# A change to a kernel

A Trainium2 kernel in raw Bass. Each change is traced through the code before it is run; then its result is given, and at the end why.

## The inputs

From the reference program:

~~~python
D_MODEL = 1024
BATCH = 1
SEQ = 1024
DEPTH = 1
DEC_BATCH = 8
DEC_SEQ = 1
PAST_LEN = 2048
PAGE_SIZE = 128
HEAD_DIM = 64
GLA_HEADS = 4
GLA_LOWRANK = 16
GLA_TAU = 16.0
GLA_CHUNK = 64
NSA_HEADS = 8
NSA_KV_HEADS = 2
NSA_GROUP = NSA_HEADS // NSA_KV_HEADS
CMP_BLOCK = 32
CMP_STRIDE = 16
CMP_HIDDEN = 64
SEL_BLOCK = 64
SEL_RATIO = SEL_BLOCK // CMP_STRIDE
SEL_TOPK = 16
WINDOW = 512
NSA_QBLOCK = 128
FORCE_SCORE = 1.0e4
MLSTM_HEADS = 4
MLSTM_CHUNK = 64
CONV_WIDTH = 4
D_FF = 4 * D_MODEL
EPS = 1e-6
GLA_W = GLA_HEADS * HEAD_DIM
NSA_W = NSA_HEADS * HEAD_DIM
KV_W = NSA_KV_HEADS * HEAD_DIM
MLSTM_W = MLSTM_HEADS * HEAD_DIM
MIX_W = GLA_W + NSA_W + MLSTM_W
IN_SPLITS = (GLA_W, GLA_W, GLA_W, GLA_W, GLA_LOWRANK,
             NSA_W, KV_W, KV_W, KV_W, KV_W, KV_W, KV_W, 3 * NSA_HEADS,
             MLSTM_W, MLSTM_W, MLSTM_HEADS, MLSTM_HEADS, MLSTM_W)
IN_W = sum(IN_SPLITS)
kernel_name = 'hybrid_gla_nsa_mlstm_step'
~~~

The reference program's inputs, by name, type and shape:

~~~text
x_prompt: float32 [1, 1024, 1024]
x_sample: float32 [8, 1, 1024]
cache_nsa_kv: float32 [1, 160, 128, 4, 2, 64]
cache_nsa_win: float32 [1, 8, 512, 2, 2, 64]
state_gla: float32 [1, 8, 4, 64, 64]
state_mlstm_c: float32 [1, 8, 4, 64, 64]
state_mlstm_n: float32 [1, 8, 4, 64]
state_mlstm_m: float32 [1, 8, 4]
state_mlstm_conv: float32 [1, 8, 3, 256]
page_table: int32 [8, 16]
norm1_g: float32 [1, 1024]
w_in: float32 [1, 1024, 3120]
gla_a_w: float32 [1, 16, 256]
gla_a_b: float32 [1, 256]
gla_norm_g: float32 [1, 64]
nsa_qk_g: float32 [1, 4, 64]
nsa_gate_b: float32 [1, 24]
cmp_pe: float32 [1, 2, 32, 64]
cmp_w1: float32 [1, 2, 32, 64, 64]
cmp_b1: float32 [1, 2, 64]
cmp_w2: float32 [1, 2, 64, 64]
cmp_b2: float32 [1, 2, 64]
ml_conv_w: float32 [1, 4, 256]
ml_conv_b: float32 [1, 256]
ml_wq: float32 [1, 4, 64, 64]
ml_wk: float32 [1, 4, 64, 64]
ml_gate_b: float32 [1, 2, 4]
ml_norm_g: float32 [1, 64]
ml_skip: float32 [1, 256]
w_out: float32 [1, 1024, 1024]
norm2_g: float32 [1, 1024]
w_up: float32 [1, 1024, 4096]
w_down: float32 [1, 4096, 1024]
~~~

## The kernel

This version passes the check below. Parts that the changes do not touch are left out, as marked.

~~~python
import concourse.bass as bass
from concourse import mybir
from contextlib import ExitStack
F32 = mybir.dt.float32
F32R = mybir.dt.float32r
U32 = mybir.dt.uint32
I32 = mybir.dt.int32
ACT = mybir.ActivationFunctionType
ALU = mybir.AluOpType
AX = mybir.AxisListType
ds = bass.ds
P = 128
D = 1024
T = 1024
NS = 8
TT = T + NS
# ... lines 17 to 33 left out
    def sem(name):
        held.append(nc.alloc_semaphore(f"{stage}_{name}"))
        return held[-1]
# ... lines 37 to 42 left out
        last = nc.tensor.matmul(out, wL, mH, start=False, stop=(k == n - 1))
# ... lines 44 to 48 left out
NCH = T // CH
NB = T // 16 - 1
# ... lines 51 to 57 left out
def project_and_prepare(nc, io, keep):
    x_p = io["x_prompt"].rearrange("b t d -> (b t) d")
    x_s = io["x_sample"].rearrange("b t d -> (b t) d")
    w_in = io["w_in"].rearrange("l d n -> (l d) n").rearrange("(k p) n -> p k n", p=P)
    xTd = io["xT"].rearrange("(k p) t -> p k t", p=P)
    zT, zS = io["zT"], io["zS"]
    ident, ones, eps, hold = keep["ident"], keep["ones"], keep["eps"], keep["hold"]
# ... lines 65 to 73 left out
    with ExitStack() as ctx:
        sb = lambda n, s, d=F32: ctx.enter_context(nc.sbuf_tensor(n, s, d))
        sem = semaphores(nc, ctx, "project")
# ... lines 77 to 87 left out
        gbias, ngb, b1 = sb("gbias", [4, 2]), sb("ngb", [P, 1])[32:56, :], sb("b1", [64, 2])
        peT = sb("peT", [P, 64])
        hi, hid, sg = (sb(n, [64, 2, 2, 64]) for n in ("hi", "hid", "sg"))
        ksq, krt = sb("ksq", [64, 2, 64]), sb("krt", [64, 2, 64])
        A, B, C, V, E = (hold[:, at:at + n] for at, n in ((HOLD_A, 6912), (HOLD_B, 2080), (HOLD_C, 2048), (HOLD_D, 4096), (HOLD_E, 4128)))
# ... lines 93 to 106 left out
        w1 = V[:, :].rearrange("p (s a r b e) -> p s a r b e", s=2, a=2, r=8, b=2)
        Z = [ctx.enter_context(nc.psum_tensor(f"pz{i}", [P, 512], F32)) for i in range(3)]
        L = [ctx.enter_context(nc.psum_tensor(f"pl{i}", [P, 512], F32)) for i in range(3)]
# ... lines 110 to 123 left out
        cb_done, cb_ready, hid_done, hi_copied, hid_ready, act_sig, act_ready = (
            sem(n) for n in ("cb_done", "cb_ready", "hid_done", "hi_copied", "hid_ready", "act_sig", "act_ready"))
# ... lines 126 to 132 left out
        with nc.Block() as block:
            @block.gpsimd
            def _(pool):
                nc.gpsimd.memset(ident[:, :], 0.0).then_inc(const_ready, 1)
                nc.gpsimd.memset(ones[:, :], 1.0)
                nc.gpsimd.memset(eps[:, :], EPS).then_inc(const_ready, 1)
# ... lines 139 to 162 left out
            def _(sp):
                def load_weights(s):
                    sp.wait_ge(wL_ready, s)
                    sp.dma_start(raw[:, :, :], w_in[:, :, COLUMNS[s]:COLUMNS[s] + P]).then_inc(raw_in, 16)
# ... lines 167 to 177 left out
                for at, n, to in GATES:
                    sp.dma_start(raw[:, :, to:to + n], w_in[:, :, at:at + n]).then_inc(raw_in, 16)
# ... lines 180 to 194 left out
                sp.dma_start(gbias[:, :], io["ml_gate_b"].rearrange("l k h -> h (l k)")).then_inc(small_in, 16)
# ... lines 196 to 238 left out
                sp.dma_start(io["w1S"][:, :], V[:, :]).then_inc(out_done, 16)
# ... lines 240 to 280 left out
            def _(pe):
# ... lines 282 to 426 left out
                pe.wait_ge(hid_ready, 1)
# ... lines 428 to 442 left out
                nc.tensor.matmul(L[2][0:64, 0:2 * NB], w2[:, 0, :], hid[:, 0, :, 0:NB], start=True, stop=True).then_inc(kc_done, 1)
# ... lines 444 to 510 left out
            def _(act):
# ... lines 512 to 529 left out
                def high_rows(t):
# ... lines 531 to 534 left out
                    nc.scalar.activation(rstd[:, t * P:t * P + n], SUM[:, 0:n], ACT.Sqrt,
                                         scale=1.0 / D, bias=eps[:, :]).then_inc(rms_ready, 1)
# ... lines 537 to 582 left out
                def roots(n):
                    for third in range(NT):
                        act.wait_ge(ssq_done, 3 * n + third + 1)
                        nc.scalar.activation(qt[:, n % 2, cols[third]], L[third][:, 0:TC], ACT.Sqrt,
                                             scale=1.0 / HD, bias=eps[:, :]).then_inc(rt_ready, 1)
# ... lines 588 to 629 left out
                nc.scalar.activation(R[64:68, :], fc, ACT.Exp).then_inc(rows_ready, 1)
                nc.scalar.activation(R[96:100, :], mm[:, 1:1 + T], ACT.Exp, scale=-1.0).then_inc(rows_ready, 1)
# ... lines 632 to 647 left out
                for slot in range(2):
                    act.wait_ge(hid_ready, slot + 1)
# ... lines 650 to 656 left out
                kv = L[2][0:64, 0:2 * NB].rearrange("p (h n) -> p h n", h=2)
                nc.scalar.activation(kcmp[:, :, 0:NB], kv, ACT.Identity, bias=b2[:, 0:1]).then_inc(kc_copied, 1)
                nc.scalar.activation(ksq[:, :, 0:NB], kv, ACT.Square, bias=b2[:, 0:1]).then_inc(kc_copied, 1)
# ... lines 660 to 663 left out
                nc.scalar.activation(krt[:, :, 0:NB], L[1][0:64, 0:2 * NB].rearrange("p (h n) -> p h n", h=2), ACT.Sqrt,
                                     scale=1.0 / HD, bias=eps[0:64, :]).then_inc(krt_ready, 1)
# ... lines 666 to 715 left out
            def _(dve):
# ... lines 717 to 799 left out
                def hidden_sum(slot):
# ... lines 801 to 803 left out
                    last.then_inc(hid_ready, 1)
# ... lines 805 to 956 left out
FULL, WIN, CMP = 1, 2, 0
# ... lines 958 to 971 left out
        self.freed, self.bank = [], []
        last_user = [-1] * 4
        ring = 0
        for u, (i, kv, heads) in enumerate(self.units):
# ... lines 976 to 998 left out
        self.by_act = [sum(1 for g in range(n) if g % 2 == 0) for n in range(len(self.groups) + 1)]
# ... lines 1000 to 1017 left out
def load_decode(sp, io, at, loaded):
    q2, ksn, kwn, v_new, gates, gbias, pages = (at[k] for k in ("q2", "ksn", "kwn", "v_new", "gates", "gbias", "pages"))
    for p in range(NPAGE):
        sp.dma_start(pages[p * 8:p * 8 + 8, :], io["page_table"][:, p:p + 1].rearrange("s a -> a s").broadcast_to([8, NS])).then_inc(loaded, 16)
    for h in range(2):
        rows = slice(h * 64, h * 64 + 64)
        sp.dma_start(q2[rows, :, :], io["qkT"][h * 256:h * 256 + 256, T:TT].rearrange("(g d) s -> d g s", d=64)).then_inc(loaded, 16)
# ... lines 1025 to 1030 left out
    for s in range(NS):
        sp.dma_start(gates[8 * s:8 * s + 8, :], io["zS"][s, NG:NG + 24].rearrange("(r b) -> r b", b=3)).then_inc(loaded, 16)
        sp.dma_start(gbias[8 * s:8 * s + 8, :], io["nsa_gate_b"][0, :].rearrange("(r b) -> r b", b=3)).then_inc(loaded, 16)
def attend_prompt(nc, io, keep, at_dec):
# ... lines 1035 to 1037 left out
    with ExitStack() as ctx:
        sb = lambda n, s, d=F32: ctx.enter_context(nc.sbuf_tensor(n, s, d))
        sem = semaphores(nc, ctx, "attend")
# ... lines 1041 to 1057 left out
        S = ctx.enter_context(nc.psum_tensor("pS", [P, 4 * 512], F32))
# ... lines 1059 to 1069 left out
        def tile_of(u):
            i, kv, heads = sched.units[u]
            return 2 * i + kv
        def weights_at(u, h, branch, c=0):
            i, kv, heads = sched.units[u]
            return ((h - heads[0]) * (TILES(i, FULL) + TILES(i, WIN)) + (0 if branch == FULL else TILES(i, FULL)) + c) * P
        with nc.Block() as block:
            @block.gpsimd
            def _(pool):
# ... lines 1079 to 1106 left out
                def scale_sliding(s):
                    u, branch, heads = sched.steps[s]
                    i, kv, _ = sched.units[u]
# ... lines 1110 to 1127 left out
            def _(sp):
# ... lines 1129 to 1132 left out
                keys = io["qkT"][4 * P:6 * P, 0:T].rearrange("(n d) t -> d n t", d=64)
                for part, cols in enumerate((slice(0, 2 * P), slice(2 * P, T))):
                    for at in (0, 64):
                        sp.dma_start(kraw[at:at + 64, :, cols], keys[:, :, cols]).then_inc(k_in[part], 16)
# ... lines 1137 to 1146 left out
            def _(pe):
                pe.wait_ge(masks_r, 1)
                pe.wait_ge(c_split, 1)
                def score(s):
                    u, branch, heads = sched.steps[s]
                    i, kv, _ = sched.units[u]
# ... lines 1153 to 1173 left out
                    keys = kv if branch == FULL else kv + 2
# ... lines 1175 to 1197 left out
                def turn(n):
                    u, kind, pair = sched.groups[n]
                    i, kv, heads = sched.units[u]
# ... lines 1201 to 1207 left out
                    if n >= 2:
                        by_act, by_dve = sched.copied(n - 1)
                        pe.wait_ge(copied_a if n % 2 == 0 else copied_v, by_act if n % 2 == 0 else by_dve)
# ... lines 1211 to 1222 left out
                def weigh(n):
                    u, kind, pair = sched.groups[n]
                    i, kv, heads = sched.units[u]
                    by_act, by_dve = sched.copied(n + 1)
                    pe.wait_ge(copied_a if n % 2 == 0 else copied_v, by_act if n % 2 == 0 else by_dve)
# ... lines 1228 to 1265 left out
            def _(act):
# ... lines 1267 to 1284 left out
                def exponentials(s):
                    u, branch, heads = sched.steps[s]
                    i, kv, _ = sched.units[u]
                    act.wait_ge(nm_ready, s + 1)
                    bank = S[:, sched.bank[s] * 512:]
                    if branch == CMP:
# ... lines 1291 to 1293 left out
                        for h in range(4):
                            last = nc.scalar.activation(pc[t % 2][:, h, :], bank[:, h * P:(h + 1) * P], ACT.Exp, bias=nm[:, s % 4, h:h + 1],
# ... lines 1296 to 1301 left out
                    for k, h in enumerate(heads):
                        at = weights_at(u, h, branch)
                        last = nc.scalar.activation(pm[:, u % 2, at:at + w], bank[:, k * w:(k + 1) * w], ACT.Exp, bias=nm[:, s % 4, k:k + 1],
# ... lines 1305 to 1313 left out
                def copy_out(t):
                    i, kv = t // 2, t % 2
# ... lines 1316 to 1320 left out
                    nc.scalar.activation(oT[:, kv * 2:kv * 2 + 2, i * P:(i + 1) * P],
# ... lines 1322 to 1345 left out
            def _(dve):
# ... lines 1347 to 1349 left out
                def low_first_keys():
                    cols = slice(0, 2 * P)
# ... lines 1352 to 1362 left out
                def row_max(s):
                    u, branch, heads = sched.steps[s]
                    i, kv, _ = sched.units[u]
# ... lines 1366 to 1375 left out
                def scale_head(s):
                    u, branch, heads = sched.steps[s]
                    i, kv, _ = sched.units[u]
                    dve.wait_ge(p_ready, s + 1)
                    if branch == CMP:
# ... lines 1381 to 1385 left out
                        for h in range(4):
                            gate = (kv * 4 + h) * 3 + CMP
# ... lines 1388 to 1391 left out
                    own = slice(heads[0], heads[-1] + 1)
# ... lines 1393 to 1395 left out
                    for h in heads:
                        at, gate = weights_at(u, h, FULL), (kv * 4 + h) * 3 + FULL
# ... lines 1398 to 1438 left out
L = 2048
# ... lines 1440 to 1444 left out
def gla_and_gather(nc, io, keep, at):
    ident, vnat, decay, onat = (keep[k] for k in ("ident", "v_nat", "decay", "onat"))
    q2, gbias, qbd, q64, gates, rows_of, of_rows, idx, sTa, hid, G = (
        at[k] for k in ("q2", "gbias", "qbd", "q64", "gates", "rows_of", "of_rows", "idx", "sTa", "hid", "G"))
    zT = io["zT"]
    cache = io["cache_nsa_kv"].rearrange("l n (g r) k h d -> (l n g) (r k h d)", r=8)
    with ExitStack() as ctx:
        sb = lambda n, s, d=F32: ctx.enter_context(nc.sbuf_tensor(n, s, d))
        sem = semaphores(nc, ctx, "gla")
        spare = keep["rows_nat"][:, :, :].rearrange("p i c -> p (i c)")
        dd = [spare[:, n * HP * 9 * P:(n + 1) * HP * 9 * P].rearrange("p (k l t) -> p k l t", k=HP, l=9) for n in range(2)]
        kd = [spare[:, 2 * HP * 9 * P:2 * HP * 9 * P + HP * 8 * P].rearrange("p (k l t) -> p k l t", k=HP, l=8), sb("kd1", [P, HP, 8, P])]
        zq = sb("zq", [P, 2, 4, P])
        eb = sb("eb", [P, 2, HP])
# ... lines 1459 to 1465 stand in the diff
        tr = keep["hs"][:, :, :, :].rearrange("p i h e -> p (i h e)")[:, 0:4 * 512].rearrange("p (a b) -> p a b", a=4)
        sc = ctx.enter_context(nc.psum_tensor("prs", [P, 1024], F32))
        ps = [ctx.enter_context(nc.psum_tensor(f"pr{i}", [P, 512], F32)) for i in range(6)]
# ... lines 1469 to 1488 stand in the diff
            sem("kt_done"), sem("kt_copied"), sem("og_done"), sem("og_copied"), sem("dl_done"), sem("g_updated"))
        with nc.Block() as block:
            @block.sync
            def _(sp):
# ... lines 1493 to 1502 stand in the diff
                        load_z(s + 1)
                    for half in range(2):
                        sp.wait_ge(gathered[half], 16 * (s + 1))
                        sp.dma_start(io["vS"][s, :, half * 8:half * 8 + 8, :].rearrange("p r (h d) -> p r h d", h=2),
                                     kv[half][:, :, 3, :, :]).then_inc(v_stored[half], 16)
# ... lines 1508 to 1510 left out
            def _(pool):
                def gather(s, half):
                    if s:
                        pool.wait_ge(f_done, NFILL * (s - 1) + 6 * half + 6)
                        pool.wait_ge(v_stored[half], 16 * s)
                    nc.gpsimd.indirect_dma_start(out=rows[:, half, :], out_offset=None, in_=cache,
                                                 in_offset=bass.IndirectOffsetOnAxis(ap=idx[:, half, s:s + 1].bitcast(U32), axis=0)
                                                 ).then_inc(gathered[half], 16)
                def keys(c):
                    pool.wait_ge(factors, c + 1)
                    pool.wait_ge(z_in[c % 2], 16 * (c // 2 + 1))
                    if c >= 2:
                        pool.wait_ge(og_done, c - 1)
                    nc.gpsimd.tensor_tensor(kd[c % 2][:, :, :, :], zq[:, c % 2, 2:4, :].unsqueeze(2).broadcast_to([P, HP, 8, P]),
                                            dd[c % 2][:, :, 0:8, :], ALU.mult).then_inc(keyed, 1)
                gather(0, 0)
                gather(0, 1)
                nc.gpsimd.memset(qbd[:, :, :], 0.0)
                nc.gpsimd.memset(rows_of[:, :], 1.0)
                nc.gpsimd.memset(of_rows[:, :], 1.0)
# ... lines 1531 to 1536 stand in the diff
                nc.gpsimd.affine_select(out=of_rows[:, :], in_=of_rows[:, :], compare_op=ALU.is_ge, fill=0.0,
                                        base=0, pattern=[[1, NR]], channel_multiplier=-4)
                nc.gpsimd.affine_select(out=lvl[:, 7, :].bitcast(I32), in_=lvl[:, 7, :].bitcast(I32), compare_op=ALU.is_equal, fill=0,
                                        base=0, pattern=[[1, P]], channel_multiplier=-1)
# ... lines 1541 to 1544 left out
                last.then_inc(masked, 1)
                pool.wait_ge(masked, 1)
                nc.gpsimd.affine_select(out=rows_of[:, :], in_=rows_of[:, :], compare_op=ALU.is_ge, fill=0.0,
                                        base=3, pattern=[[4, 16]], channel_multiplier=-1)
                nc.gpsimd.affine_select(out=of_rows[:, :], in_=of_rows[:, :], compare_op=ALU.is_ge, fill=0.0,
                                        base=3, pattern=[[-1, NR]], channel_multiplier=4)
                for l in range(NL):
# ... lines 1552 to 1554 left out
                    last = nc.gpsimd.affine_select(out=v, in_=v, compare_op=ALU.is_gt, fill=0,
                                                   base=half, pattern=[[2 * half, nb], [0, half]], channel_multiplier=-1)
                last.then_inc(masked, 1)
                pool.wait_ge(masked, 2)
                for l in range(NL):
                    half = 1 << l
                    v = lvl[:, l, :].bitcast(I32).rearrange("p (b h c) -> p b h c", h=2, c=half)[:, :, 1, :]
                    nb = P // (2 * half)
# ... lines 1563 to 1573 stand in the diff
                    half, f = n // 6, n % 6
                    if f == 0:
                        pe.wait_ge(gathered[half], 16 * (s + 1))
                    if NFILL * s + n >= 2:
# ... lines 1578 to 1614 stand in the diff
                        pe.wait_ge(sc_used, 8 * c + l)
                    for hp in range(HP):
                        for side in range(2):
                            rws = slice(side * 64, side * 64 + 64)
                            k, q = ((zq[rws, c % 2, 2 + hp, :], zq[rws, c % 2, hp, :]) if l == NL else
                                    (kd[c % 2][rws, hp, l, :], dd[c % 2][rws, hp, l, :]))
                            last = nc.tensor.matmul(side_sc[:, side, hp, :], k, q, start=True, stop=True)
                    last.then_inc(sc_done, 1)
# ... lines 1623 to 1629 left out
                def keys_by_values(c):
                    pe.wait_ge(kt_copied, c + 1)
                    for hp in range(HP):
                        last = nc.tensor.matmul(dl[:, hp * P:(hp + 1) * P], kn[:, hp, :], vnat[:, c, hp * P:(hp + 1) * P],
                                                start=True, stop=True)
# ... lines 1635 to 1640 stand in the diff
                    for h in range(4):
                        nc.tensor.matmul(og[:, h * 64:(h + 1) * 64], pT[:, h % 2, h // 2, :], vnat[:, c, h * 64:(h + 1) * 64], start=(h == 0), stop=False)
                    for hp in range(HP):
# ... lines 1644 to 1671 stand in the diff
                    if done >= 4:
                        act.wait_ge(f_used, done - 3)
                    nc.scalar.activation(tr[:, n % 4, :], TP[n % 2][:, :], ACT.Copy).then_inc(copied_a, 1)
# ... lines 1675 to 1682 stand in the diff
                def decays(c):
                    nc.scalar.drain()
                    nc.scalar.activation(dd[c % 2][:, :, :, :], dd[c % 2][:, :, :, :], ACT.Exp, scale=-1.0 / 16.0).then_inc(factors, 1)
                sizes(0)
                decays(0)
                for it in range(NCH + 1):
                    for n in range(NFILL if it < NCH else 6):
                        if n in by_act and it < NCH:
                            copy_fill(it, n)
                        if n == 0 and it:
                            copy_hidden(it - 1)
# ... lines 1694 to 1706 stand in the diff
                    b = decay[:, :, c * P:(c + 1) * P]
                    for l in levels:
                        if l < NL:
                            half = 1 << l
                            nb = P // (2 * half)
                            blocks = b.rearrange("p k (b w) -> p k b w", w=2 * half)
                            last = nc.vector.tensor_tensor(dd[c % 2][:, :, l, :].rearrange("p k (b w) -> p k b w", w=2 * half), blocks,
                                                           blocks[:, :, :, half - 1:half].broadcast_to([P, HP, nb, 2 * half]), ALU.subtract)
                        elif l == KEND:
                            last = nc.vector.tensor_tensor(dd[c % 2][:, :, KEND, :], b, b[:, :, P - 1:P].broadcast_to([P, HP, P]), ALU.subtract)
                        else:
                            last = nc.vector.tensor_copy(dd[c % 2][:, :, QIN, :], b)
                    return last
                def queries(c):
                    q = zq[:, c % 2, 0:2, :]
                    dve.wait_ge(z_in[c % 2], 16 * (c // 2 + 1))
                    nc.vector.tensor_scalar(q, q, HD ** -0.5, None, ALU.mult)
                    dve.wait_ge(factors, c + 1)
                    nc.vector.tensor_copy(eb[:, c % 2, :].unsqueeze(2), dd[c % 2][:, :, QIN, P - 1:P])
                    nc.vector.drain()
                    dve.wait_ge(keyed, c + 1)
                    nc.vector.tensor_tensor(dd[c % 2][:, :, QIN, :], q, dd[c % 2][:, :, QIN, :], ALU.mult)
                    nc.vector.tensor_tensor(dd[c % 2][:, :, 0:NL, :], q.unsqueeze(2).broadcast_to([P, HP, NL, P]), dd[c % 2][:, :, 0:NL, :],
                                            ALU.mult).then_inc(queried, 1)
                def merge(c, l):
                    nc.vector.drain()
                    if l == 0 and c:
                        dve.wait_ge(og_done, c)
                    if l == 0 and c == 0:
                        dve.wait_ge(setup, 1)
                    dve.wait_ge(sc_done, 8 * c + l + 1)
                    nc.vector.tensor_copy(carry[0:1, 0:1], eb[0:1, 0, 0:1])
                    nc.vector.copy_predicated(pT[:, :, :, :], lvl[:, l, :].unsqueeze(1).unsqueeze(1).broadcast_to([P, 2, HP, P]),
                                              side_sc).then_inc(sc_used, 1)
                def update(c):
                    dve.wait_ge(og_done, c + 1)
                    dve.wait_ge(dl_done, c + 1)
                    for h in range(4):
                        rws = slice((h % 2) * 64, (h % 2) * 64 + 64)
                        last = nc.vector.scalar_tensor_tensor(out=G[rws, h // 2, rws], in0=G[rws, h // 2, rws],
                                                              scalar=eb[rws, c % 2, h // 2:h // 2 + 1], in1=dl[rws, h * 64:h * 64 + 64],
                                                              op0=ALU.mult, op1=ALU.add)
                    last.then_inc(g_updated, 1)
                def copy_fill(s, n):
                    done = NFILL * s + n
                    dve.wait_ge(f_done, done + 1)
                    if done >= 4:
                        dve.wait_ge(f_used, done - 3)
                    nc.vector.tensor_copy(tr[:, n % 4, :], TP[n % 2][:, :]).then_inc(copied_v, 1)
                def add_hidden(s):
                    dve.wait_ge(hid_copied, s + 1)
                    for h in range(2):
# ... lines 1759 to 1792 stand in the diff
    hold = keep["hold"]
    wide = lambda n: hold[:, STEP_AT + n * HP * NS * 65:STEP_AT + (n + 1) * HP * NS * 65].rearrange("p (k s e) -> p k s e", k=HP, s=NS)
    return {
        "vb": wide(0), "vm": wide(1), "Cs": wide(2), "Gs": wide(3)[:, :, :, 0:64],
# ... lines 1797 to 1804 left out
def load_steps(sp, io, at, loads):
# ... lines 1806 to 1811 left out
    for h in range(4):
        rws, hp = slice((h % 2) * 64, (h % 2) * 64 + 64), h // 2
# ... lines 1814 to 1825 left out
def constants_of_steps(nc, pool, keep, at, laid):
# ... lines 1827 to 1839 left out
    nc.gpsimd.affine_select(out=own4[:, :, :], in_=own4[:, :, :], compare_op=ALU.is_ge, fill=0.0,
                            base=0, pattern=[[-32, 4], [-4, 8]], channel_multiplier=1)
    for j in range(4):
        nc.gpsimd.tensor_copy(qp[:, :, :].rearrange("p (a j) c -> p a j c", j=4)[:, :, j, j * 8:j * 8 + 8],
                              at["qbd"][:, :, :].rearrange("p (a j) c -> p a j c", j=4)[:, :, j, :])
    for h in range(2):
        nc.gpsimd.drain()
        rws = slice(h * 64, h * 64 + 64)
# ... lines 1848 to 1852 left out
        last = nc.gpsimd.tensor_copy(b2k[rws, :], b2[:, 0:1])
    last.then_inc(laid, 1)
    pool.wait_ge(laid, 2)
    nc.gpsimd.affine_select(out=own4[:, :, :], in_=own4[:, :, :], compare_op=ALU.is_ge, fill=0.0,
# ... lines 1857 to 1861 left out
def mlstm_prompt(nc, io, keep, at):
    ident, vnat, mqk, mknat, R, RN, hs = (keep[k] for k in ("ident", "v_nat", "mqk", "mk_nat", "rows", "rows_cols", "hs"))
    with ExitStack() as ctx:
        sb = lambda n, s, d=F32: ctx.enter_context(nc.sbuf_tensor(n, s, d))
        sem = semaphores(nc, ctx, "mlstm")
# ... lines 1867 to 1880 left out
        setup, masks_r, wc_done, wc_ready, pw_done, w_ready, st_done, p_ready, kw_ready = (
            sem(n) for n in ("setup", "masks_r", "wc_done", "wc_ready", "pw_done", "w_ready", "st_done", "p_ready", "kw_ready"))
        pa_done, pd_done, num_done, c_updated, h_ready, step_in, laid, v_ready, gates_high, gates_ready = (
            sem(n) for n in ("pa_done", "pd_done", "num_done", "c_updated", "h_ready", "step_in", "laid", "v_ready", "gates_high", "gates_ready"))
        with nc.Block() as block:
            @block.sync
            def _(sp):
                load_steps(sp, io, at, step_in)
                for h in range(4):
                    rws, cols = slice((h % 2) * 64, (h % 2) * 64 + 64), slice((h % 2) * 64, (h % 2) * 64 + 64)
# ... lines 1891 to 1893 left out
            def _(pool):
# ... lines 1895 to 1898 left out
                nc.gpsimd.affine_select(out=sel127[:, :], in_=sel127[:, :], compare_op=ALU.not_equal, fill=1.0,
                                        base=-(P - 1), pattern=[[0, P]], channel_multiplier=1).then_inc(setup, 1)
                nc.gpsimd.affine_select(out=spread, in_=spread, compare_op=ALU.not_equal, fill=1.0,
                                        base=0, pattern=[[-1, 4], [0, P]], channel_multiplier=1)
                nc.gpsimd.drain()
                nc.gpsimd.affine_select(out=spread, in_=spread, compare_op=ALU.not_equal, fill=1.0,
                                        base=-32, pattern=[[-1, 4], [0, P]], channel_multiplier=1).then_inc(setup, 1)
                nc.gpsimd.affine_select(out=maskT, in_=maskT, compare_op=ALU.is_ge, fill=-BIG,
                                        base=0, pattern=[[0, 4], [1, P]], channel_multiplier=-1).then_inc(setup, 1)
                constants_of_steps(nc, pool, keep, at, laid)
            @block.tensor
            def _(pe):
                pe.wait_ge(setup, 1)
# ... lines 1912 to 1914 left out
                def scores(c):
# ... lines 1916 to 1924 left out
                    for hp in range(HP):
                        for side in range(2):
                            rws = slice(side * 64, side * 64 + 64)
# ... lines 1928 to 1954 left out
            def _(act):
                nc.scalar.activation(gates_r[:, :], R[0:64, :], ACT.Copy).then_inc(gates_high, 1)
                nc.scalar.activation(ident_r[:, :], ident[:, :], ACT.Copy)
                act.wait_ge(setup, 2)
                nc.scalar.activation(spread_r[:, :, :], spread, ACT.Copy)
                act.wait_ge(setup, 3)
# ... lines 1961 to 1964 left out
                for c in range(NCH):
# ... lines 1966 to 1968 left out
                    for h in range(4):
                        last = nc.scalar.activation(wT[:, c % 2, h, :], pw[c % 2][:, h * P:(h + 1) * P], ACT.Exp, bias=RN[:, c, 4 + h:5 + h])
# ... lines 1971 to 2011 left out
def decode_steps(nc, io, keep, at):
    ident, eps, ones, mixS, mqd, dcd = (keep[k] for k in ("ident", "eps", "ones", "mixS", "mqk_dec", "decay_dec"))
    onat, hs, RN, uact = (keep[k] for k in ("onat", "hs", "rows_cols", "uact"))
    gated = keep["hold"][:, GATE_AT:GATE_AT + HP * TT]
    vb, Gs, vm, Cs, qk, m0, gi, gf, gb, blk = (at[n] for n in ("vb", "Gs", "vm", "Cs", "qk", "m0", "gi", "gf", "gb", "blk"))
    win, qp, own8, pick64, oN, q64, kwn, v_new, gates, rows_of, of_rows = (
        at[n] for n in ("win", "qp", "own8", "pick64", "oN", "q64", "kwn", "v_new", "gates", "rows_of", "of_rows"))
    with ExitStack() as ctx:
        sb = lambda n, s, d=F32: ctx.enter_context(nc.sbuf_tensor(n, s, d))
        sem = semaphores(nc, ctx, "step")
        kv = sb("kvd", [P, HP, NS, 65])
        lf, wc, wl, em = (sb(n, [P, HP, NS]) for n in ("lf", "wcd", "wld", "emd"))
        mt, C, stored = at["mt"], at["C"], at["sample_out"]
        qbd, qbm = sb("qbd", [P, HP, NS, 2]), sb("qbm", [P, HP, NS, 2])
# ... lines 2026 to 2028 left out
        S = sb("Sw", [NR, WIN_ROWS])
# ... lines 2030 to 2039 left out
        zeroed, kt_done, copied_v, copied_a, sc_done, new_done, mx_ready, p_ready, pt_done, pt_copied, av_done, reduced, nat_done = (
# ... lines 2041 to 2047 left out
        with nc.Block() as block:
            @block.gpsimd
            def _(pool):
                nc.gpsimd.memset(qbd[:, :, :, :], 0.0)
                nc.gpsimd.memset(qbm[:, :, :, :], 0.0)
                nc.gpsimd.memset(S[:, :], 0.0).then_inc(zeroed, 1)
# ... lines 2054 to 2057 left out
                nc.gpsimd.tensor_tensor(gated, at["gr"], at["sigr"], ALU.mult).then_inc(gated_done, 1)
# ... lines 2059 to 2061 left out
            def _(sp):
# ... lines 2063 to 2069 left out
                sp.dma_start(io["grS"][:, :], gated).then_inc(stored, 16)
# ... lines 2071 to 2140 left out
            def _(act):
                nc.scalar.activation(dcd[:, :, :], dcd[:, :, :], ACT.Exp, scale=1.0 / 16.0).then_inc(G_FACT, 1)
# ... lines 2143 to 2165 left out
                act.wait_ge(zeroed, 1)
                act.wait_ge(mx_ready, 1)
                nc.scalar.activation(S[:, 1:WIN_ROWS], SC[0:NR, 1:WIN_ROWS], ACT.Exp, bias=mx[:, :], accum_out=den[:, :])
                nc.scalar.activation(en[:, :], sn[:, :], ACT.Exp, bias=mx[:, :]).then_inc(p_ready, 1)
# ... lines 2170 to 2173 left out
                nc.scalar.activation(sqo[:, :, :, :], heads(RG, 1), ACT.Sqrt, scale=1.0 / HD, bias=eps[0:64, :]).then_inc(G_RT, 1)
# ... lines 2175 to 2178 left out
                nc.scalar.activation(sqo[:, :, :, :], heads(RM, 2), ACT.Sqrt, scale=1.0 / HD, bias=eps[0:64, :]).then_inc(M_RT, 1)
                act.wait_ge(ssh_ready, 1)
                nc.scalar.activation(ssh[:, :], ssh[:, :], ACT.Sqrt, scale=1.0 / HD, bias=eps[:, :]).then_inc(rth_ready, 1)
            @block.vector
            def _(dve):
# ... lines 2184 to 2195 left out
                dve.wait_ge(zeroed, 1)
# ... lines 2197 to 2204 left out
                nc.vector.tensor_tensor(Gs, Gs, kv[:, :, :, 0:64], ALU.add).then_inc(G_STATE, 1)
# ... lines 2206 to 2282 left out
def decode_tail(nc, io, keep, at):
    ident, eps, ones, g4, b2, mixS = (keep[k] for k in ("ident", "eps", "ones", "g4", "b2", "mixS"))
    qp, ip, own8, pick64, oN, w2d, cb, b2k = (at[n] for n in ("qp", "ip", "own8", "pick64", "oN", "w2d", "cb", "b2k"))
    q64, gates, rows_of, of_rows, ksn, v_new, sTa, hid = (
        at[k] for k in ("q64", "gates", "rows_of", "of_rows", "ksn", "v_new", "sTa", "hid"))
    with ExitStack() as ctx:
        sb = lambda n, s, d=F32: ctx.enter_context(nc.sbuf_tensor(n, s, d))
        prompt_out, sample_out, first_in, gains_in = (at[n] for n in ("prompt_out", "sample_out", "first_in", "gains_in"))
        sem = semaphores(nc, ctx, "blocks", (prompt_out, sample_out, first_in, gains_in))
# ... lines 2292 to 2302 left out
        S = scratch[0:NR, 6 * NS * P:6 * NS * P + L]
# ... lines 2304 to 2309 left out
        earlier = sb("earlier", [16, 30, 30])
# ... lines 2311 to 2316 left out
        warm = sb("warm", [1, 2])
# ... lines 2318 to 2327 left out
        with nc.Block() as block:
# ... lines 2329 to 2435 left out
            def _(act):
# ... lines 2437 to 2439 left out
                for j in range(2):
                    nc.scalar.activation(sg[:, j, :, :], hid[:, j, :, :], ACT.Sigmoid, bias=cb[:, j:j + 1]).then_inc(sg_ready, 1)
# ... lines 2442 to 2449 left out
                nc.scalar.activation(rt[:, 0:NBD], CB[0:NR, P:P + NBD], ACT.Sqrt, scale=1.0 / HD, bias=eps[0:NR, :]).then_inc(rt_ready, 1)
                nc.scalar.activation(warm[:, 1:2], eps[0:1, :], ACT.Exp)
                act.wait_ge(c_max, 1)
                nc.scalar.activation(pc[:, 0:NBD], pc[:, 0:NBD], ACT.Exp, bias=mc[:, :], accum_out=dc[:, :]).then_inc(c_exp, 1)
# ... lines 2454 to 2460 left out
                for b in range(4):
                    act.wait_ge(s_pen, b + 1)
                    at_b = slice(b * 512, (b + 1) * 512)
                    nc.scalar.activation(S[:, at_b], S[:, at_b], ACT.Exp, bias=mx[:, :], accum_out=den4[:, b:b + 1]).then_inc(s_exp, 1)
                nc.scalar.activation(en[:, :], sn[:, :], ACT.Exp, bias=mx[:, :]).then_inc(en_ready, 1)
                act.wait_ge(ssh_ready, 1)
                nc.scalar.activation(ssh[:, :], ssh[:, :], ACT.Sqrt, scale=1.0 / HD, bias=eps[:, :]).then_inc(rth_ready, 1)
# ... lines 2468 to 2595 left out
def mix_and_mixer(nc, io, keep, hH, hL):
    ident, eps, ones, uact, onat, nsaT, hs, mixS, pool_flat = (
        keep[k] for k in ("ident", "eps", "ones", "uact", "onat", "nsaT", "hs", "mixS", "onat_flat"))
# ... lines 2599 to 2604 left out
    with ExitStack() as ctx:
        sb = lambda n, s, d=F32: ctx.enter_context(nc.sbuf_tensor(n, s, d))
        sem = semaphores(nc, ctx, "mixer")
# ... lines 2608 to 2647 left out
        with nc.Block() as block:
# ... lines 2649 to 2795 left out
            def _(act):
# ... lines 2797 to 2823 left out
                def root(third):
                    act.wait_ge(sum_done, third + 1)
                    nc.scalar.activation(rn[:, cols[third]], SUM[third][:, 0:TC], ACT.Sqrt, scale=1.0 / D, bias=eps[:, :]).then_inc(rt_done, 1)
# ... lines 2827 to 3050 left out
        sb = lambda n, s, d=F32: ctx.enter_context(nc.sbuf_tensor(n, s, d))
        keep = {"ident": sb("ident", [P, P]), "eps": sb("eps", [P, 1]), "ones": sb("ones", [P, P])}
# ... lines 3053 to 3105 left out
    arrays, io = {}, {}
# ... lines 3107 to 3109 left out
        io[name] = nc.dram_tensor(f"in_{name}_dram", a.shape, _mybir.dt.from_np(a.dtype), kind="ExternalInput").ap()
# ... lines 3111 to 3117 left out
~~~

## The check

Each version is built for the chip and then run in the instruction-level simulator with its race detector on. The run must end, and the outputs must be finite and agree with the reference within bounds. A version can fail by a data race, a semaphore race, a deadlock, NaN or inf, wrong values, a read of memory that it has not written, or a refusal by the build. The simulator fills memory that was never written with NaN and refuses most reads of bytes that still belong to an earlier tile. The race detector takes semaphore waits and drains, with what follows from them, as order. Queue order serves between TensorE's matmuls and transposes, except in the row-tile case below; on another engine it does not order a compute instruction's write after an earlier compute instruction's read, whatever the distance. It also counts as data races, when nothing orders them, two engines on one PSUM bank and 32-partition quadrant, reads included; two matmuls from different row tiles of one tiling mode into one bank and quadrant; and two Pool instructions in which different Q7 cores both read or both write the same 16 partitions, the cores being counted from each operand's start partition. A wait on an engine's compute instruction covers its earlier compute instructions. Most reads of SBUF or PSUM bytes last written under another tensor's name are refused, padding included.

## Change 1, to the kernel above

~~~diff
--- before.py
+++ after.py
@@ -1459,7 +1459,7 @@
         lvl = sb("lvl", [P, 8, P], U32)
         pT = sb("pTg", [P, 2, HP, P])
         kn = sb("kn", [P, HP, P])
-        carry = sb("carry", [1, 1])
+        carry, warm = sb("carry", [1, 1]), sb("warm_exp", [1, 1])
         rows = sb("page_rows", [P, 2, 8 * 512])
         kv = [rows[:, half, :].rearrange("p (r k h d) -> p r k h d", r=8, k=4, h=2) for half in range(2)]
         w1 = sb("w1_heads", [P, 2, 16, 2, 64])
@@ -1469,20 +1469,23 @@
         TP, HIDP, og, kt = ps[0:2], ps[2:4], ps[4], ps[5]
         side_sc = sc[:, :].rearrange("p (b x) -> p b x", b=2)[:, :, 0:2 * P].rearrange("p b (k t) -> p b k t", k=2)
         HID = [HIDP[h][:, 0:2 * P].rearrange("p (j g) -> p j g", j=2) for h in range(2)]
-        SCP = HIDP[0][:, 2 * P:3 * P]
+        ORDER = (2, 2, 0, 0, 1, 1)
+        SCP = og[:, 2 * P:3 * P]
         dl = kt[:, 256:512]
         NFILL = 12
-        by_act = (0, 2, 4, 5, 6, 7, 8, 10)
-        by_dve = (1, 3, 9, 11)
+        by_act = (0, 2, 3, 4, 5, 6, 7, 8, 10)
+        by_dve = (1, 9, 11)
+        first_level = lambda c: 6 if c < NCH - 1 else 4
         def copies(s, n):
             own = by_act if n in by_act else by_dve
             return len(own) * s + own.index(n) + 1
-        zeroed, gated, setup, masked = sem("zeroed"), sem("gated"), sem("setup"), sem("masked")
+        zeroed, gated, q_laid, setup, masked = sem("zeroed"), sem("gated"), sem("q_laid"), sem("setup"), sem("masked")
         z_in, w_in, gathered, v_stored = (
-            [sem(f"z_in{i}") for i in range(2)], sem("w_in"), [sem(f"gathered{i}") for i in range(2)],
+            [sem(f"z_in{i}") for i in range(2)], [sem(f"w_in{i}") for i in range(2)], [sem(f"gathered{i}") for i in range(2)],
             [sem(f"v_stored{i}") for i in range(2)])
         f_done, copied_a, copied_v, f_used, hid_copied, hid_ready = (
             sem("f_done"), sem("copied_a"), sem("copied_v"), sem("f_used"), sem("hid_copied"), sem("hid_ready"))
+        sc_kept = sem("sc_kept")
         diffs, factors, keyed, queried, sc_done, sc_used = (
             sem("diffs"), sem("factors"), sem("keyed"), sem("queried"), sem("sc_done"), sem("sc_used"))
         kt_done, kt_copied, og_done, og_copied, dl_done, g_updated = (
@@ -1493,10 +1496,16 @@
                 def load_z(c):
                     sp.dma_start(zq[:, c % 2, :, :], zT[GQ:GQ + 4 * P, c * P:(c + 1) * P].rearrange("(j p) t -> p j t", p=P)
                                  ).then_inc(z_in[c % 2], 16)
+                def load_w1(half):
+                    at = slice(half * 8, half * 8 + 8)
+                    for j in range(2):
+                        sp.dma_start(w1[:, j, at, :, :],
+                                     io["w1S"].rearrange("p (j r w e) -> p j r w e", j=2, r=16, w=2)[:, j, at, :, :]).then_inc(w_in[half], 16)
                 load_z(0)
+                load_w1(0)
                 load_z(1)
                 sp.wait_ge(gathered[0], 16)
-                sp.dma_start(w1[:, :, :, :, :].rearrange("p j r w e -> p (j r w e)"), io["w1S"][:, :]).then_inc(w_in, 16)
+                load_w1(1)
                 for s in range(NS):
                     if 1 <= s < NCH - 1:
                         sp.wait_ge(og_done, s)
@@ -1531,6 +1540,7 @@
                 nc.gpsimd.memset(G[:, :, :], 0.0)
                 nc.gpsimd.memset(pT[:, :, :, :], 0.0)
                 nc.gpsimd.memset(lvl[:, :, :].bitcast(I32), 1).then_inc(zeroed, 1)
+                keys(0)
                 pool.wait_ge(zeroed, 1)
                 nc.gpsimd.affine_select(out=rows_of[:, :], in_=rows_of[:, :], compare_op=ALU.is_ge, fill=0.0,
                                         base=0, pattern=[[-4, 16]], channel_multiplier=1)
@@ -1563,11 +1573,10 @@
                     last = nc.gpsimd.affine_select(out=v, in_=v, compare_op=ALU.is_ge, fill=0,
                                                    base=0, pattern=[[-2 * half, nb], [0, half]], channel_multiplier=1)
                 last.then_inc(setup, 1)
-                keys(0)
                 for c in range(NCH - 1):
                     gather(c + 1, 0)
+                    gather(c + 1, 1)
                     keys(c + 1)
-                    gather(c + 1, 1)
             @block.tensor
             def _(pe):
                 def fill(s, n):
@@ -1578,37 +1587,37 @@
                         prior = (s, n - 2) if n >= 2 else (s - 1, n + NFILL - 2)
                         pe.wait_ge(copied_a if prior[1] in by_act else copied_v, copies(*prior))
                     for u in range(4):
-                        token = kv[half][:, (f % 2) * 4 + u, f // 2, :, :].rearrange("p h d -> p (h d)")
+                        token = kv[half][:, (f % 2) * 4 + u, ORDER[f], :, :].rearrange("p h d -> p (h d)")
                         last = nc.tensor.transpose(TP[n % 2][:, u * P:(u + 1) * P], token, ident[:, :])
                     last.then_inc(f_done, 1)
                 def use(s, n):
                     half, f = n // 6, n % 6
                     pe.wait_ge(copied_a if n in by_act else copied_v, copies(s, n))
-                    if f < 4:
-                        j = f // 2
-                        if n == 0:
-                            pe.wait_ge(w_in, 16)
-                            if s:
-                                pe.wait_ge(hid_ready, s)
+                    j = ORDER[f]
+                    if j < 2:
+                        if n in (2, 8):
+                            pe.wait_ge(w_in[half], 32)
+                        if n == 2 and s:
+                            pe.wait_ge(hid_ready, s)
                         for u in range(4):
                             r = half * 8 + (f % 2) * 4 + u
                             for h in range(2):
                                 rws = slice(h * 64, h * 64 + 64)
                                 last = nc.tensor.matmul(HID[h][:, j, :], w1[rws, j, r, :, :].rearrange("d w e -> d (w e)"),
                                                         tr[rws, n % 4, u * P:(u + 1) * P],
-                                                        start=(j == 0 and r == 0), stop=(h == 1 and j == 1 and r == 15))
+                                                        start=(j == 0 and r == 0), stop=(j == 1 and r == 15))
                     else:
-                        if n == 4:
-                            pe.wait_ge(gated, 1)
+                        if n == 0:
+                            pe.wait_ge(sc_kept, s) if s else pe.wait_ge(q_laid, 1)
+                        if n == 6 and s:
+                            pe.wait_ge(og_copied, s)
                         for u in range(4):
-                            r = half * 8 + (f - 4) * 4 + u
+                            r = half * 8 + (f % 2) * 4 + u
                             last = nc.tensor.matmul(SCP[:, r * 8:r * 8 + 8], tr[:, n % 4, u * P:(u + 1) * P], qbd[:, s, :],
-                                                    start=False, stop=r == 15)
+                                                    start=True, stop=True)
                     last.then_inc(f_used, 1)
                 def level(c, l):
                     if l == 0:
-                        if c == 0:
-                            pe.wait_ge(setup, 1)
                         pe.wait_ge(keyed, c + 1)
                         pe.wait_ge(queried, c + 1)
                     if 8 * c + l:
@@ -1635,6 +1644,8 @@
                     last.then_inc(dl_done, 1)
                 def outputs(c):
                     pe.wait_ge(sc_used, 8 * c + 8)
+                    if c == NCH - 1:
+                        pe.wait_ge(sc_kept, NS)
                     if c:
                         pe.wait_ge(og_copied, c)
                         pe.wait_ge(g_updated, c)
@@ -1644,28 +1655,30 @@
                         last = nc.tensor.matmul(og[:, hp * P:(hp + 1) * P], dd[c % 2][:, hp, QIN, :], G[:, hp, :],
                                                 start=False, stop=hp == HP - 1)
                     last.then_inc(og_done, 1)
-                for it in range(NCH + 1):
-                    for n in range(NFILL if it < NCH else 4):
-                        if it < NCH:
-                            fill(it, n)
+                for it in range(NCH):
+                    for n in range(NFILL):
+                        fill(it, n)
                         if n < 2 and it:
                             level(it - 1, n + 6)
-                        if n >= 6 and it < NCH:
-                            level(it, n - 6)
-                        if n and it < NCH:
+                        if first_level(it) <= n < first_level(it) + 8:
+                            level(it, n - first_level(it))
+                        if n:
                             use(it, n - 1)
-                        elif n == 0 and it:
+                        elif it:
                             use(it - 1, NFILL - 1)
                         if n == 3 and it:
                             outputs(it - 1)
-                        if n == 5:
+                        if n == 6:
                             turn_keys(it)
-                        if n == 8:
+                        if n == 9:
                             keys_by_values(it)
+                use(NCH - 1, NFILL - 1)
+                outputs(NCH - 1)
             @block.scalar
             def _(act):
                 act.wait_ge(gated, 1)
                 nc.scalar.activation(gates[:, :], gates[:, :], ACT.Sigmoid)
+                nc.scalar.activation(warm[:, :], keep["eps"][0:1, :], ACT.Exp)
                 def copy_fill(s, n):
                     done = NFILL * s + n
                     act.wait_ge(f_done, done + 1)
@@ -1675,8 +1688,11 @@
                 def copy_hidden(s):
                     act.wait_ge(f_used, NFILL * (s + 1))
                     for h in range(2):
-                        nc.scalar.activation(hid[h * 64:h * 64 + 64, :, s, :], HID[h][0:64, :, :], ACT.Copy)
-                    nc.scalar.activation(sTa[:, :, s * 8:s * 8 + 8], SCP.rearrange("p (r c) -> p r c", r=16), ACT.Copy).then_inc(hid_copied, 1)
+                        last = nc.scalar.activation(hid[h * 64:h * 64 + 64, :, s, :], HID[h][0:64, :, :], ACT.Copy)
+                    last.then_inc(hid_copied, 1)
+                def copy_scores(s):
+                    act.wait_ge(f_used, NFILL * s + 8)
+                    nc.scalar.activation(sTa[:, :, s * 8:s * 8 + 8], SCP.rearrange("p (r c) -> p r c", r=16), ACT.Copy).then_inc(sc_kept, 1)
                 def sizes(c):
                     act.wait_ge(diffs, c + 1)
                     nc.scalar.activation(dd[c % 2][:, :, :, :], dd[c % 2][:, :, :, :], ACT.Abs)
@@ -1694,13 +1710,15 @@
                         if n == 4 and it:
                             act.wait_ge(og_done, it)
                             nc.scalar.activation(onat[:, it - 1, 0:256], og[:, 0:256], ACT.Copy).then_inc(og_copied, 1)
-                        if n == 6:
+                        if n == 7:
                             act.wait_ge(kt_done, it + 1)
                             nc.scalar.activation(kn[:, :, :], kt[:, 0:2 * P].rearrange("p (k c) -> p k c", k=2), ACT.Copy).then_inc(kt_copied, 1)
                         if n == 8 and it + 1 < NCH:
                             sizes(it + 1)
                         if n == 10 and it + 1 < NCH:
                             decays(it + 1)
+                        if n == 9:
+                            copy_scores(it)
             @block.vector
             def _(dve):
                 def differences(c, levels):
@@ -1759,34 +1777,36 @@
                         own = hid[h * 64:h * 64 + 64, :, s, 0:NBD]
                         last = nc.vector.tensor_tensor(own, HID[h][64:P, :, 1:P], own, ALU.add)
                     last.then_inc(hid_ready, 1)
+                nc.vector.tensor_tensor(gates[:, :], gates[:, :], gbias[:, :], ALU.add).then_inc(gated, 1)
                 differences(0, range(9)).then_inc(diffs, 1)
                 dve.wait_ge(zeroed, 1)
                 for h in range(2):
                     rws = slice(h * 64, h * 64 + 64)
-                    nc.vector.tensor_copy(qbd[rws, :, h * 4:h * 4 + 4], q2[rws, :, :].rearrange("p g s -> p s g"))
+                    last = nc.vector.tensor_copy(qbd[rws, :, h * 4:h * 4 + 4], q2[rws, :, :].rearrange("p g s -> p s g"))
                     nc.vector.tensor_copy(q64[:, :].rearrange("p (s h g) -> p s h g", h=2, g=4)[:, :, h, :],
                                           q2[rws, :, :].rearrange("p g s -> p s g"))
-                nc.vector.tensor_tensor(gates[:, :], gates[:, :], gbias[:, :], ALU.add).then_inc(gated, 1)
-                for it in range(NCH + 1):
-                    for n in range(NFILL if it < NCH else 5):
-                        if n in by_dve and it < NCH:
+                last.then_inc(q_laid, 1)
+                for it in range(NCH):
+                    for n in range(NFILL):
+                        if n in by_dve:
                             copy_fill(it, n)
                         if n == 1 and it:
                             add_hidden(it - 1)
                         if n < 2 and it:
                             merge(it - 1, n + 6)
-                        if n == 4:
-                            if it:
-                                update(it - 1)
-                            if it < NCH:
-                                nc.vector.drain()
-                                queries(it)
-                        if n == 5 and it + 1 < NCH:
-                            differences(it + 1, range(0, 4))
-                        if n == 6 and it + 1 < NCH:
-                            differences(it + 1, range(4, 9)).then_inc(diffs, 1)
-                        if n >= 6:
-                            merge(it, n - 6)
+                        if n == 2:
+                            nc.vector.drain()
+                            queries(it)
+                        if n == 4 and it:
+                            update(it - 1)
+                        if first_level(it) <= n < first_level(it) + 8:
+                            merge(it, n - first_level(it))
+                        if it + 1 < NCH and n in (5, 6, 7):
+                            last = differences(it + 1, (range(0, 4), range(4, 6), range(6, 9))[n - 5])
+                            if n == 7:
+                                last.then_inc(diffs, 1)
+                add_hidden(NCH - 1)
+                update(NCH - 1)
 STEP_AT = 2112
 GATE_AT = 16512
 def place_steps(sb, keep):
~~~

### Trace

1. The hunks.
- `warm` ("warm_exp", [1,1]) is added.
- `ORDER` is added; `SCP` moves from bank `HIDP[0]` to `og` (ps[4]) columns 256:384; fill 3 moves from DVE to ACT; `first_level` is 6, or 4 for c = 7.
- New semaphores `q_laid`, `sc_kept`; `w_in` becomes two.
- `w1` is loaded in halves of r, two DMAs each.
- Pool: `keys(0)` moves before the affine selects; both gathers precede `keys(c + 1)`.
- PE: `fill` uses `ORDER[f]`; score matmuls become `start=True, stop=True`; `stop` of `HID` changes; `level` loses `wait_ge(setup, 1)`; `outputs(7)` waits `sc_kept`; the loop is re-timed.
- ACT: warm Exp, `copy_scores` at n = 9, `kn` copy at n = 7.
- DVE: gate add first, `q_laid`, loop re-timed.

2. Constants: `NCH` = 8 = `NS`, since `zq` chunks are P wide and T = 1024. `copies`: 9 ACT copies and 3 DVE copies per trip; `copies(0, 3)` = 3 on `copied_a`. Both `fill` and `use` take the engine from `by_act`, so counts follow.

3. `w_in[half]` receives two DMAs, waited at 32, the full count. `use(s, 2)` reads r 0..3 (half 0), `use(s, 8)` r 8..11 (half 1). With `ORDER`, j < 2 occurs for n = 2..5 and 8..11; the first of each group carries the wait. Closed.

4. `HID` accumulation. `start` at j = 0, r = 0 is n = 2, for each h in its own bank. j = 1, r = 0 (n = 4) finds cleared bits and overwrites, as the Trainium skill (PSUM — Partial Sum Buffer) states for a matmul without `first_mm`. `pe.wait_ge(hid_ready, s)` at n = 2 follows `add_hidden`, itself behind `hid_copied`. Closed.

5. Bank `og`, PE against ACT, for s = 1. Accesses: `use(1,0)`, `use(1,1)` write SCP; `outputs(0)` writes columns 0:256 at n = 3; ACT copies them at n = 4; `use(1,6)`, `use(1,7)` write SCP; `copy_scores(1)` reads.
- `use(1,0)` waits `sc_kept` ≥ 1, after `copy_scores(0)`; for s ≥ 2 this also covers ACT's earlier `onat` copy.
- The `onat` copy waits `og_done` ≥ 1, covering `use(1,0..1)` by PE order.
- `use(1,6)` waits `og_copied` ≥ 1.
- `copy_scores(1)` waits `f_used` ≥ 20, that is `use(1,7)`.
- The next PE write is `use(2,0)`, waiting `sc_kept` ≥ 2.
- `outputs(7)` waits `sc_kept` ≥ 8.
Does `start=(h == 0)` in `outputs` lose scores r 0..7? It clears bits, not data, and each score matmul starts alone; K = 128 through block-diagonal `qbd` needs no accumulation. Closed. All users of this bank span 128 rows, so no row-tile clash.

6. ACT's trip `it` = 8. The context keeps `for it in range(NCH + 1)` with `range(6)`: `copy_hidden(7)` waits `f_used` ≥ 96, met by `use(7, 11)`; the `onat` copy waits `og_done` ≥ 8, met by `outputs(7)`. n = 7 and n = 9 are not reached. Totals agree.

7. Levels for c = 6 and c = 7. In trip 6, n = 6..11 give `level(6, 0..5)`; trip 7, n = 0, 1 give levels 6, 7; n = 4..11 give `level(7, 0..7)`. DVE merges mirror this. `merge(7,0)` waits `og_done` ≥ 7, from `outputs(6)` at PE n = 3, before. `level(7,0)` needs `queried` ≥ 8 from `queries(7)` at DVE n = 2. Order is consistent.

8. Can `queries(it)` at n = 2 close a cycle through Pool? `queries(1)` waits `factors` ≥ 2 and `keyed` ≥ 2. `keys(1)` follows `gather(1, 1)`, which waits `f_done` ≥ 12, that is `fill(0,11)`, reachable in trip 0, and `v_stored[1]` ≥ 16. SP stores `vS` for s = 0 without waiting `og_done`. For s = 2: `gather(2,·)` needs `v_stored` ≥ 32, behind `sp.wait_ge(og_done, 1)`, so `outputs(0)` at PE trip 1, n = 3, which needs `sc_used` ≥ 8 from merges at DVE n = 0, 1. `keys(2)` waits `og_done` ≥ 1 and `factors` ≥ 3 (ACT trip 1, n = 10, from `diffs` ≥ 3 at DVE trip 1, n = 7). All lie in trip 1. `queries(2)` also needs `z_in[0]` ≥ 32, loaded at SP s = 1. No cycle.

9. `keys(0)` early. It waits `factors` ≥ 1: ACT needs `gated` (now DVE's first instruction) and `diffs`. `zeroed` is incremented before `keys(0)`. `setup` comes later but only `merge(0,0)` waits on it. `level` touches neither `lvl` nor `pT`, so the removed wait is harmless. `q_laid` follows `zeroed` and both `qbd` copies. `keys` reads unscaled key halves `zq[.., 2:4]`; `queries` writes `dd` only after `keyed`. Closed.

10. ACT cycles. `copy_scores(it)` at n = 9 needs `use(it,7)`, issued at PE n = 8 after `fill(it,8)` (needs copy 6) and `level(it,2)` (needs merge 1 at DVE n = 7). ACT n = 7: `copy_fill(7)` then `kt_done`, from `turn_keys` at PE n = 6. ACT n = 8: `copy_fill(8)`, `sizes` waits `diffs` from DVE n = 7, behind `merge(it,1)` needing PE n = 7. `use(it,6)` at PE n = 7 needs `og_copied`, ACT n = 4. `keys_by_values` at n = 9 needs `kt_copied`. All point backwards.

11. `differences(it + 1)` writes `dd[(it+1) % 2]` at n = 5..7. Last readers: `level(it-1, ·)` and `outputs(it-1)` on PE, covered by `update(it-1)` at n = 4, `dve.wait_ge(og_done, c + 1)`; Pool `keys(it-1)`, covered by `keyed`; DVE's own `queries(it-1)`, separated by the drains in `merge`. Closed.

12. `eb`. `queries(it)` writes slot it % 2; `update(it-2)` read it at n = 4 of the prior trip, with drains between. `merge` reads `eb[0:1, 0, 0:1]` after its drain; the write in `queries` follows the added drain. `update(it-1)` reads the other slot. `zq` slot it % 2 reloads after `og_done`, later than `queried`.

13. Bank `kt`. `turn_keys(it)` at n = 6 writes it while `update(it-1)` reads `dl`. `level(it,0)` does not order this, since `queried` now precedes `update`. For it ≤ 6, `turn_keys` precedes any level waiting on a merge after `update`; for it = 7, `level(7,1)` at n = 5 waits `merge(7,0)`, issued after `update(6)`. The body of `turn_keys` is left out. In the old loop it ran at n = 5, before `level(it,0)`, so `queried` never ordered it there; the order came from elsewhere. One printed old route: `use(it,3)` waited on DVE's copy of fill 3, but that copy came before `update` at n = 4, so it did not supply the order either. The change removes no printed link. `update(it-1)` now sits at the same n = 4. `update(7)` waits `og_done` ≥ 8 and `dl_done` ≥ 8; ACT's `kn` read precedes `keys_by_values`.

14. DVE tail. `add_hidden(7)` waits `hid_copied` ≥ 8, so ACT's and DVE's reads of `HIDP` do not overlap. `G` is read by `outputs(c)` after `g_updated` ≥ c. The warm Exp reads `eps`, written in the first stage, and writes its own tile.

15. Bank TP: fill 3 on ACT reads `TP[1]` after `f_done`; `fill(5)` waits for that copy. `tr` slot reuse waits `f_used` ≥ done − 3.

16. Weighing. No printed line leaves a race or cycle. The riskiest new access is SCP sharing bank `og`, closed by `pe.wait_ge(og_copied, s)` and the two `sc_kept` waits. The open point is the unprinted `turn_keys`. The forecast is a pass.

Verdict before the run: it passes the check (chance of passing: 77 in 100).

### Result

The version passed the check.

## Why change 1 passed

A near version failed with a data race:

~~~text
PsumBankConflict: PSUM bank conflict (core 0): Activation READ(pr4) and the earlier PE WRITE(pr4) both use PSUM bank 6, partitions 0-31, and nothing orders them: the earlier instruction is PE instruction #4133 and engine Activation is only synchronized with PE instructions through #4124.
Prior Instruction I-8489 :  PE Matmult wait:S[gla_q_laid]>=1 out=[dt.float32@pr4_set+384:[[512, 128], [1, 8]]] in=[dt.float32@qbd_n_set+8:[[64, 128], [1, 8]], dt.float32@hs_set:[[2080, 128], [1, 128]]] start_tensor_calc=True stop_tensor_calc=True tile_size=(128, 128) tile_position=(0, 0) 
[cut]
~~~

From that version to this one (the hunks that bear on the fault; 5 others are left out):

~~~diff
--- before.py
+++ after.py
@@ -1470,10 +1470,10 @@
         side_sc = sc[:, :].rearrange("p (b x) -> p b x", b=2)[:, :, 0:2 * P].rearrange("p b (k t) -> p b k t", k=2)
         HID = [HIDP[h][:, 0:2 * P].rearrange("p (j g) -> p j g", j=2) for h in range(2)]
-        ORDER = ((2, 2, 0, 0, 1, 1), (0, 0, 1, 1, 2, 2))
-        SCP = [og[:, (2 + n) * P:(3 + n) * P] for n in range(2)]
+        ORDER = (2, 2, 0, 0, 1, 1)
+        SCP = og[:, 2 * P:3 * P]
         dl = kt[:, 256:512]
         NFILL = 12
-        by_act = (0, 2, 4, 5, 6, 7, 8, 10)
-        by_dve = (1, 3, 9, 11)
+        by_act = (0, 2, 3, 4, 5, 6, 7, 8, 10)
+        by_dve = (1, 9, 11)
         first_level = lambda c: 6 if c < NCH - 1 else 4
         def copies(s, n):
@@ -1609,8 +1609,10 @@
                     else:
                         if n == 0:
-                            pe.wait_ge(q_laid, 1)
+                            pe.wait_ge(sc_kept, s) if s else pe.wait_ge(q_laid, 1)
+                        if n == 6 and s:
+                            pe.wait_ge(og_copied, s)
                         for u in range(4):
                             r = half * 8 + (f % 2) * 4 + u
-                            last = nc.tensor.matmul(SCP[s % 2][:, r * 8:r * 8 + 8], tr[:, n % 4, u * P:(u + 1) * P], qbd[:, s, :],
+                            last = nc.tensor.matmul(SCP[:, r * 8:r * 8 + 8], tr[:, n % 4, u * P:(u + 1) * P], qbd[:, s, :],
                                                     start=True, stop=True)
                     last.then_inc(f_used, 1)
@@ -1684,11 +1687,11 @@
                     nc.scalar.activation(tr[:, n % 4, :], TP[n % 2][:, :], ACT.Copy).then_inc(copied_a, 1)
                 def copy_hidden(s):
-                    act.wait_ge(f_used, NFILL * s + 10)
+                    act.wait_ge(f_used, NFILL * (s + 1))
                     for h in range(2):
                         last = nc.scalar.activation(hid[h * 64:h * 64 + 64, :, s, :], HID[h][0:64, :, :], ACT.Copy)
                     last.then_inc(hid_copied, 1)
                 def copy_scores(s):
-                    act.wait_ge(f_used, NFILL * (s + 1))
-                    nc.scalar.activation(sTa[:, :, s * 8:s * 8 + 8], SCP[s % 2].rearrange("p (r c) -> p r c", r=16), ACT.Copy).then_inc(sc_kept, 1)
+                    act.wait_ge(f_used, NFILL * s + 8)
+                    nc.scalar.activation(sTa[:, :, s * 8:s * 8 + 8], SCP.rearrange("p (r c) -> p r c", r=16), ACT.Copy).then_inc(sc_kept, 1)
                 def sizes(c):
                     act.wait_ge(diffs, c + 1)
@@ -1704,9 +1707,9 @@
                             copy_fill(it, n)
                         if n == 0 and it:
-                            copy_scores(it - 1)
+                            copy_hidden(it - 1)
                         if n == 4 and it:
                             act.wait_ge(og_done, it)
                             nc.scalar.activation(onat[:, it - 1, 0:256], og[:, 0:256], ACT.Copy).then_inc(og_copied, 1)
-                        if n == 6:
+                        if n == 7:
                             act.wait_ge(kt_done, it + 1)
                             nc.scalar.activation(kn[:, :, :], kt[:, 0:2 * P].rearrange("p (k c) -> p k c", k=2), ACT.Copy).then_inc(kt_copied, 1)
@@ -1715,6 +1718,6 @@
                         if n == 10 and it + 1 < NCH:
                             decays(it + 1)
-                        if n == 11:
-                            copy_hidden(it)
+                        if n == 9:
+                            copy_scores(it)
             @block.vector
             def _(dve):
~~~

The weakest place is `SCP = og[:, 2 * P:3 * P]`, which puts the score matmuls into `pr4`, a bank ScalarE reads twice in each of trips 1 to 7. The deciding rule is in the message and in the Trainium skill (PSUM — Partial Sum Buffer), which agree: two engines on one bank and quadrant collide even at disjoint columns.

The near version double-buffered by columns, `SCP[s % 2]`, inside that one bank. I-8489 is the first matmul of `use(1, 0)`: offset 384 is `SCP[1]`, `qbd` offset 8 is s = 1, and its wait is `q_laid`. The reader is likely `copy_scores(0)`, which waited for `f_used` ≥ 12, that is `use(0, 11)`. The counts fit: four transposes of `fill(1, 1)` and four matmuls of `level(0, 7)` lie between #4124 and #4133.

The passing version closes this with `pe.wait_ge(sc_kept, s) if s else pe.wait_ge(q_laid, 1)`, so `use(s, 0)` follows `copy_scores(s - 1)`. `copy_scores(s)` now runs at n = 9 behind `f_used` ≥ `NFILL * s + 8`, after `use(s, 7)`, the last score write. `pe.wait_ge(og_copied, s)` at n = 6 keeps the second half of the scores off the `onat` copy. A run on the chip: not run.

The trace in hindsight. No step's conclusion is false here; the "added drain" of step 12 is the old drain, moved with `queries` from n = 4 to n = 2. Step 5 decided it: it listed every access to bank `og` and named the `sc_kept` wait before `use(1,0)`, the line the near version lacked. Its `f_used` ≥ 20 recounts as 12 + 8.

Step 13 rested on the left-out body of `turn_keys`; the pass settles, for the simulator's race detector only, that the write to `kt` is ordered against `update`'s read of `dl`. Step 2 inferred `NCH` = 8 with `CH` left out, and step 14 relied on unprinted ordering between stages for `eps`.

To carry over. When a matmul output moves into a PSUM bank that ScalarE also reads, list every access to that bank per trip and find a semaphore between each TensorE write and each read, in both directions. Alternating column ranges within one bank does not replace that wait.
